# A change to a kernel

A Trainium2 kernel in Tile for eight cores. Each change is traced through the code before it is run; then its result is given, and at the end why.

## The inputs

From the reference program:

~~~python
D_MODEL = 1024
BATCH = 1
SEQ = 512
DEPTH = 1
N_MEM = 256
EPS = 1e-6
FOX_HEADS = 8
FOX_HEAD_DIM = 64
FOX_WIDTH = FOX_HEADS * FOX_HEAD_DIM
Q_BLOCK = 128
GDN_HEADS = 4
GDN_HEAD_DIM = 128
GDN_WIDTH = GDN_HEADS * GDN_HEAD_DIM
CONV_WIDTH = 4
CHUNK = 64
MIX_WIDTH = FOX_WIDTH + GDN_WIDTH
IN_PROJ_SIZES = (FOX_WIDTH, FOX_WIDTH, FOX_WIDTH, FOX_HEADS,
                 GDN_WIDTH, GDN_WIDTH, GDN_WIDTH, GDN_WIDTH, GDN_HEADS, GDN_HEADS)
IN_PROJ_WIDTH = sum(IN_PROJ_SIZES)
SPLIT_POINTS = tuple(np.cumsum(IN_PROJ_SIZES)[:-1].tolist())
MEM_HEADS = 4
MEM_HEAD_DIM = D_MODEL // MEM_HEADS
D_FF = 2816
FFN_RESIDUAL_WEIGHT = 0.5
kernel_name = 'hymba_fox_gdn_macaron_sandwich_memory'
~~~

The reference program's inputs, by name, type and shape, before any split over the cores:

~~~text
x: bfloat16 [1, 512, 1024]
mem: bfloat16 [1, 256, 1024]
ffn1_pre_norm: bfloat16 [1, 1024]
ffn1_w_gate: bfloat16 [1, 1024, 2816]
ffn1_w_up: bfloat16 [1, 1024, 2816]
ffn1_w_down: bfloat16 [1, 2816, 1024]
ffn1_post_norm: bfloat16 [1, 1024]
mix_pre_norm: bfloat16 [1, 1024]
w_in: bfloat16 [1, 1024, 3600]
fox_f_bias: bfloat16 [1, 8]
gdn_conv_w: bfloat16 [1, 4, 1536]
gdn_a_log: bfloat16 [1, 4]
gdn_dt_bias: bfloat16 [1, 4]
gdn_out_norm: bfloat16 [1, 128]
w_out: bfloat16 [1, 1024, 1024]
mix_post_norm: bfloat16 [1, 1024]
mem_pre_norm: bfloat16 [1, 1024]
mem_kv_norm: bfloat16 [1, 1024]
mem_w_q: bfloat16 [1, 1024, 1024]
mem_w_kv: bfloat16 [1, 1024, 2048]
mem_w_o: bfloat16 [1, 1024, 1024]
mem_post_norm: bfloat16 [1, 1024]
ffn2_pre_norm: bfloat16 [1, 1024]
ffn2_w_gate: bfloat16 [1, 1024, 2816]
ffn2_w_up: bfloat16 [1, 1024, 2816]
ffn2_w_down: bfloat16 [1, 2816, 1024]
ffn2_post_norm: bfloat16 [1, 1024]
~~~

## The kernel

This version passes the check below. Parts that the changes do not touch are left out, as marked.

~~~python
import ml_dtypes
import numpy as np
import concourse.bass as bass
from concourse import mybir
ALL = ("core_a", "core_b", "hbm")
G8 = [list(range(8))]
AF = mybir.ActivationFunctionType
OP = mybir.AluOpType
BF = mybir.dt.bfloat16
HF = mybir.dt.float16
I32 = mybir.dt.int32
F32 = mybir.dt.float32
EPS = 1e-6
NEG = -1e30
def input_shard_spec():
    return {
        "mem": (None, "hbm", None),
        "ffn1_w_gate": (None, None, ALL),
        "ffn1_w_up": (None, None, ALL),
        "ffn1_w_down": (None, ALL, None),
        "ffn2_w_gate": (None, None, ALL),
        "ffn2_w_up": (None, None, ALL),
        "ffn2_w_down": (None, ALL, None),
        "mem_w_q": (None, None, ("core_a", "core_b")),
        "mem_w_o": (None, ("core_a", "core_b"), None),
    }
TAGS = {'h0sq': 'vs', 'sqf0': 'sq', 'hq0': 'vs', 'qg0': 'pt1', 'nt0': 'pt2', 'hw0': 'pt1', 'mu0': 'mu', 'hgx0': 'LT', 'hing0': 'x0', 'na0_l': 'na_l', 'na0_r': 'na_r', 'nb0_l': 'na_l', 'nb0_r': 'nb_r', 'sqf1': 'sq', 'hq1': 'vs', 'qg1': 'pt1', 'nt1': 'pt2', 'hw1': 'pt1', 'mu1': 'mu', 'hgx1': 'LT', 'hing1': 'x0', 'na1_l': 'na_l', 'na1_r': 'na_r', 'nb1_l': 'na_l', 'nb1_r': 'nb_r', 'sqf2': 'sq', 'hq2': 'vs', 'qg2': 'pt1', 'nt2': 'pt2', 'hw2': 'pt1', 'mu2': 'mu', 'hgx2': 'LT', 'hing2': 'x0', 'na2_l': 'na_l', 'na2_r': 'na_r', 'nb2_l': 'na_l', 'nb2_r': 'nb_r', 'h0': 'h0', 'h1': 'p1_h', 'h2': 'h0', 'h3': 'p1_h',
# ... lines 28 to 115 left out
def _consts_f32():
    p = np.arange(128)[:, None]
    j = np.arange(128)[None, :]
    return np.concatenate([(p == j), (p <= j), np.ones((128, 128)), (p % 64 == j % 64)], 1).astype(np.float32)
def kernel(tc, ins, outs):
# ... lines 121 to 125 left out
    PE, V, A, P, SP = nc.tensor, nc.vector, nc.scalar, nc.gpsimd, nc.sync
    def mm(o, lhsT, rhs, start=True, stop=True, **k):
        return PE.matmul(o, lhsT, rhs, start=start, stop=stop, **k)
    from contextlib import ExitStack
    with ExitStack() as es:
        es.enter_context(tc.manual_schedule(engines={mybir.EngineType.Activation, mybir.EngineType.SP,
                                                     mybir.EngineType.Pool, mybir.EngineType.PE}))
# ... lines 133 to 135 left out
        def sb(shape, dt, name):
            return pool.tile(shape, dt, name=name, tag=TAGS.get(name, name))
        def pa(shape=(128, 512), dt=F32):
            return psA.tile(list(shape), dt, name="pa", tag="pa")
        def pb(shape=(128, 512), dt=F32):
            return psB.tile(list(shape), dt, name="pb", tag="pb")
# ... lines 142 to 147 left out
        SP.dma_start(out=grow0[:], in_=ins["ffn1_pre_norm"][0, :].rearrange("(b f) -> b f", f=128))
        cb = sb([128, cb_np.shape[1]], BF, "cb")
        SP.dma_start(out=cb[:], in_=cbt[:])
# ... lines 151 to 154 left out
        def C(n):
            o, w = offs[n]
            return cb[:, o:o + w]
        ident, ones = C("ident"), C("ones")
        id32, utri32, ones32 = cf[:, 0:128], cf[:, 128:256], cf[:, 256:384]
        pair32 = cf[:, 384:512]
        def ffn_weights(n):
            wg = sb([128, 8, 352], BF, f"wg{n}")
            wu = sb([128, 8, 352], BF, f"wu{n}")
            wd = sb([128, 3, 1024], BF, f"wd{n}")
            for h in range(2):
                for w, nm in ((wg, "gate"), (wu, "up")):
                    SP.dma_start(out=w[:, h * 4:h * 4 + 4, :],
                                 in_=ins[f"ffn{n}_w_{nm}"][0, h * 512:(h + 1) * 512, :].rearrange("(b p) n -> p b n", p=128))
            SP.dma_start(out=wd[:, 0:2, :], in_=ins[f"ffn{n}_w_down"][0, 0:256, :].rearrange("(b p) n -> p b n", p=128))
            SP.dma_start(out=wd[0:96, 2, :], in_=ins[f"ffn{n}_w_down"][0, 256:352, :])
            return wg, wu, wd
        w1 = ffn_weights(1)
        SP.dma_start(out=cf[:], in_=cft[:])
# ... lines 174 to 176 left out
        SP.dma_start(out=scal[:, 0:1], in_=ins["gdn_a_log"][0:1, bass.ds(hd, 1)].broadcast_to([128, 1]))
        SP.dma_start(out=scal[:, 1:2], in_=ins["gdn_dt_bias"][0:1, bass.ds(hd, 1)].broadcast_to([128, 1]))
        SP.dma_start(out=scal[:, 2:3], in_=ins["fox_f_bias"][0:1, bass.ds(pid, 1)].broadcast_to([128, 1]))
# ... lines 180 to 182 left out
        SP.dma_start(out=cw[:, 0, :], in_=cwv[bass.ds(hd * 128, 128), :])
        SP.dma_start(out=cw[:, 1, :], in_=cwv[bass.ds(hd * 128 + 512, 128), :])
        SP.dma_start(out=cw[0:64, 2, :], in_=cwv[bass.ds(pid * 64 + 1024, 64), :])
        SP.dma_start(out=cw[64:128, 2, :], in_=cwv[bass.ds(oth * 64 + 1024, 64), :])
        xo = sb([64, 1024], BF, "xo")
        SP.dma_start(out=xo[:], in_=ins["x"][0, bass.ds(pid * 64, 64), :])
        win = sb([128, 8, 643], BF, "win")
        sections = [(0, 64, pid * 64), (64, 64, pid * 64 + 512), (128, 128, hd * 128 + 1544),
                    (256, 128, hd * 128 + 2056), (384, 64, pid * 64 + 2568), (448, 64, oth * 64 + 2568),
# ... lines 192 to 194 left out
        for o, w, s in sections:
            SP.dma_start(out=win[:, :, o:o + w], in_=winv[:, :, bass.ds(s, w)])
        gon = sb([128, 64], BF, "gon")
        SP.dma_start(out=gon[:], in_=ins["gdn_out_norm"][0, bass.ds((pid % 2) * 64, 64)].unsqueeze(0).broadcast_to([128, 64]))
        g2row = sb([128, 512], BF, "g2row")
        for hf in range(2):
            SP.dma_start(out=g2row[hf * 64:(hf + 1) * 64, :],
                         in_=ins["ffn2_post_norm"][0:1, hf * 512:(hf + 1) * 512].broadcast_to([64, 512]))
        recv1 = sb([128, 4, 1024], HF, "recv1")
        recv2 = recv1[:].bitcast(BF)
        uT1 = sb([128, 8, 8, 64], HF, "uT1")
        uT2 = uT1
        mixr = sb([128, 8, 64], HF, "mixr")
        Gall = sb([128, 8, 8, 128], HF, "Gall")
        VOall = sb([128, 8, 1024], HF, "VOall")
        every = Gall[:].rearrange("p r b m -> p (r b m)").bitcast(BF)[:, 0:4096].rearrange("p (j r f) -> p j r f", j=2, r=8)
        cc = es.enter_context(tc.collective(
            replica_groups=G8, sems=22,
            shared_outs=[recv1[:], uT1[:], mixr[:], Gall[:], VOall[:]]))
        sems = list(cc.sems)
        def send(dst, src, acq, **k):
            s = sems.pop(0)
            inc = cc.remote_dma_broadcast_einops(dst, src, remote_sem=s, **k)
            cc.wait_inc(s, inc, acquire=[acq])
        def bc(ap, n):
            return ap.unsqueeze(2).broadcast_to([ap.shape[0], ap.shape[1], n])
        eps_t = sb([128, 1], F32, "eps_t")
# ... lines 222 to 224 left out
        def rstd_cols(ss, width, name):
            sh = list(ss.shape)
            l, r = sb(sh, F32, name + "_l"), sb(sh, F32, name + "_r")
            A.activation(l[:], ss, AF.Ln, bias=eps_t[0:sh[0], :], scale=1.0 / width)
            A.activation(r[:], l[:], AF.Exp, scale=-0.5)
            return r
        def lnexp():
            A.preload_act_table_set("natural_log_exp_and_others")
# ... lines 233 to 236 left out
        for _ in range(15):
            mm(wps[:], wz[:, 0:128], wz[:])
        def gain(n):
            i = gnames.index(n)
            return gcol[:, i * 8:i * 8 + 8]
        def busy(n, w=512):
            ps = pa()
            for _ in range(n):
                mm(ps[:, 0:w], wz[:, 0:128], wz[:, 0:w])
        u0 = sb([128, 8, 512], HF, "u0")
        junk0 = sb([128, 1024], BF, "junk0")
        junkv = sb([128, 1024], BF, "junkv")
        ea = sb([128, 1], F32, "ea")
        xsall = sb([128, 4, 1024], HF, "xs")
        xs = [xsall[:, i, :] for i in range(4)]
        with tc.manual_schedule(engines={mybir.EngineType.DVE, mybir.EngineType.Activation}):
            ss = [sb([128, 2], F32, f"xss{g}") for g in range(2)]
            for g in range(2):
                A.activation(junk0[:], xt[2 * g][:], AF.Square, accum_out=ss[g][:, 0:1])
                V.scalar_tensor_tensor(junkv[:], xt[2 * g + 1][:], 1.0, xt[2 * g + 1][:], OP.mult, OP.mult,
                                       accum_out=ss[g][:, 1:2])
            st = [rstd_cols(ss[g][:], 1024, f"xr{g}") for g in range(2)]
            for q in range(2):
# ... lines 260 to 264 left out
            g0ps = pa([128, 8], BF)
            PE.transpose(g0ps[:], grow0[:], ident[0:8, 0:8])
            g0col = sb([128, 8], F32, "g0col")
            V.tensor_copy(g0col[:], g0ps[:])
        tps = [pb([128, 2, 512], HF) for _ in range(2)] + [pa([128, 2, 512], HF) for _ in range(2)]
        for i in range(4):
            for b in range(8):
                PE.transpose(tps[b // 2][:, b % 2, i * 128:(i + 1) * 128], xs[i][:, b * 128:(b + 1) * 128], id16[:])
        busy(1)
        for t in (1, 0, 3, 2):
            for q in range(2):
                b = 2 * t + q
                if t % 2 == 0:
                    A.activation(u0[:, b, :], tps[t][:, q, :], AF.Copy, scale=g0col[:, b:b + 1])
                else:
                    V.tensor_scalar(u0[:, b, :], tps[t][:, q, :], g0col[:, b:b + 1], None, OP.mult)
        msz = [128, 128, 96]
        mt = sb([128, 1024], BF, "mt")
        SP.dma_start(out=mt[:], in_=ins["mem"][0, :, :])
        wkv = sb([128, 8, 512], BF, "wkv")
        wkvv = ins["mem_w_kv"][0, :, :].rearrange("(b p) n -> p b n", p=128)
        SP.dma_start(out=wkv[:, :, 0:256], in_=wkvv[:, :, bass.ds(hd * 256, 256)])
        wq = sb([128, 8, 256], BF, "wq")
        SP.dma_start(out=wq[:], in_=ins["mem_w_q"][0, :, :].rearrange("(b p) n -> p b n", p=128))
        def memstats():
            mss = sb([128, 1], F32, "mss")
            A.activation(junk0[:], mt[:], AF.Square, accum_out=mss[:])
            mr = rstd_cols(mss[:], 1024, "mr")
            ms = sb([128, 1024], HF, "ms")
            V.tensor_scalar(ms[:], mt[:], mr[:], None, OP.mult)
            mem_s.append(ms)
        mem_s = []
        def ffn(w, u_of, recv, n, hooks):
            wg, wu, wd = w
            A.preload_act_table(AF.Silu)
            acc = []
            for m in range(3):
                acc.append((pa(), pa()) if m < 2 else (pa(), pb()))
            order = (2, 0, 3, 1, 6, 7, 4, 5) if n == 1 else range(8)
            for bs, ms in [(order[:5], range(3))] + [(order[5:], (m,)) for m in range(3)]:
                for b in bs:
                    for m in ms:
                        for t in range(2):
                            mm(acc[m][t][0:msz[m], :], (wg, wu)[t][:, b, m * 128:m * 128 + msz[m]], u_of(b),
                               start=b == order[0], stop=b == order[7])
            aT = sb([128, 3, 512], HF if n == 1 else BF, f"aT{n}")
            for m in range(3):
                k = msz[m]
                s = sb([128, 512], HF, f"silu{n}{m}")
                A.activation(s[0:k, :], acc[m][0][0:k, :], AF.Silu)
                V.tensor_tensor(aT[0:k, m, :].rearrange("p (t s a) -> p s t a", t=4, s=8),
                                acc[m][1][0:k, :].rearrange("p (s t a) -> p s t a", t=4, s=8),
                                s[0:k, :].rearrange("p (s t a) -> p s t a", t=4, s=8), OP.mult)
            hooks.get("mid", lambda: None)()
            lnexp()
            fp = sb([128, 4, 1024], HF if n == 1 else BF, f"fp{n}")
            early = {}
            def down(t, hf, ms):
                for m in ms:
                    k = msz[m]
                    mm(early[t, hf][:], aT[0:k, m, t * 128:(t + 1) * 128], wd[0:k, m, hf * 512:(hf + 1) * 512],
                       start=m == 0, stop=m == 2)
            for t in range(2):
                for hf in range(2):
                    early[t, hf] = pa()
                    down(t, hf, (0, 1))
            for t in range(4):
                if t == 2:
                    hooks.get("down", lambda: None)()
                for hf in range(2):
                    if t < 2:
                        down(t, hf, (2,))
                    else:
                        early[t, hf] = pa()
                        down(t, hf, (0, 1, 2))
                    ps = early[t, hf]
                    if hf == 0:
                        A.activation(fp[:, t, 0:512], ps[:], AF.Copy)
                    else:
                        V.tensor_copy(fp[:, t, 512:1024], ps[:])
                if n == 1 and t == 3:
                    mem_s.append(fp)
                send(recv[:, t, :], fp[:, t, :], recv[:, t, :], rearrange="R (S a) f -> S (R a) f")
            hooks.get("end", lambda: None)()
        diag = sb([128, 12, 128], BF, "diag")
        cw32 = sb([128, 12], F32, "cw32")
        V.tensor_copy(cw32[:], cw[:].rearrange("p a b -> p (a b)"))
        for j in (1, 0, 2):
            for i in range(4):
                V.tensor_scalar(diag[:, j * 4 + i, :], ident, cw32[:, j * 4 + i:j * 4 + i + 1], None, OP.mult)
        pads = []
        for j in range(3):
            pad = sb([128, 515], HF, f"pad{j}")
            P.memset(pad[:, 0:3], 0.0)
            pads.append(pad)
        sc32 = sb([128, 3], F32, "sc32")
        V.tensor_copy(sc32[:], scal[:])
        A.activation(ea[:], sc32[:, 0:1], AF.Exp)
        gcol = sb([128, 64], F32, "gcol")
        G1 = sb([128, 3, 8], F32, "G1")
        G1X2 = sb([128, 3, 8], F32, "G1X2")
        G1SQ = sb([128, 3, 8], HF, "G1SQ")
        G12 = sb([128, 3, 8], F32, "G12")
        G2O = (16, 32, 56)
        h0 = sb([128, 8, 64], F32, "h0")
        h0sq = sb([128, 8, 64], BF, "h0sq")
        def gains():
            gps = pb([128, 64], BF)
            PE.transpose(gps[:], grow[:], ident[0:64, 0:64])
            V.tensor_copy(gcol[:], gps[:])
            V.tensor_scalar(G1[:, 0, :], gcol[:, 8:16], 0.5, None, OP.mult)
            V.tensor_copy(G1[:, 1, :], gcol[:, 24:32])
            V.tensor_copy(G1[:, 2, :], gcol[:, 48:56])
            V.tensor_scalar(G1X2[:], G1[:], 2.0, None, OP.mult)
            V.tensor_tensor(G1SQ[:], G1[:], G1[:], OP.mult)
            for k in range(3):
                V.tensor_tensor(G12[:, k, :], G1[:, k, :], gcol[:, G2O[k]:G2O[k] + 8], OP.mult)
        def own():
            xop = pb([128, 8, 64], BF)
            for b in range(8):
                PE.transpose(xop[:, b, :], xo[:, b * 128:(b + 1) * 128], ident[0:64, 0:64])
            A.activation(h0[:], xop[:], AF.Copy)
            A.activation(h0sq[:], h0[:], AF.Square)
        ffn(w1, lambda b: u0[:, b, :], recv1, 1, {"mid": gains, "down": lambda: (memstats(), own())})
        def bcm(ap, n):
            return ap.unsqueeze(1).broadcast_to([ap.shape[0], n, ap.shape[1]])
        def norms(k, f, hin, ssin, uT=None):
            with tc.manual_schedule(engines={mybir.EngineType.DVE, mybir.EngineType.Activation, mybir.EngineType.Pool, mybir.EngineType.PE, mybir.EngineType.SP}):
                hgx, hing = pre_in[k]
                H = (slice(0, 4), slice(4, 8))
                sqf = sb([128, 8, 64], BF, f"sqf{k}")
                hq = sb([128, 8, 64], BF, f"hq{k}")
                qg = sb([128, 8, 64], F32, f"qg{k}")
                for z in range(2):
                    A.activation(sqf[:, H[z]], f[z][:], AF.Square)
                    V.tensor_tensor(hq[:, H[z]], f[z][:], hgx[:, H[z]], OP.mult)
                    V.tensor_tensor(qg[:, H[z]], f[z][:], bc(G12[:, k, H[z]], 64), OP.mult)
                if k:
                    busy(1)
                ps = pa([128, 64])
                for b in range(8):
                    mm(ps[:], ones, sqf[:, b, :], start=b == 0, stop=b == 7)
                pq = pa([128, 2, 64])
                for b in range(8):
                    mm(pq[:, 0, :], G1SQ[:, k, b:b + 1].broadcast_to([128, 128]), sqf[:, b, :], start=b == 0, stop=b == 7)
                for b in range(8):
                    mm(pq[:, 1, :], ones, hq[:, b, :], start=b == 0, stop=b == 7)
                r = rstd_cols(ps[:], 1024, f"na{k}")
                for _ in range(3):
                    fill()
                if k:
                    busy((0, 6, 13)[k])
                ssh = sb([128, 64], F32, f"ssh{k}")
                V.tensor_tensor(ssh[:], pq[:, 0, :], r[:], OP.mult)
                V.tensor_tensor(ssh[:], ssh[:], pq[:, 1, :], OP.add)
                V.tensor_tensor(ssh[:], ssh[:], r[:], OP.mult)
                V.tensor_tensor(ssh[:], ssh[:], ssin[:], OP.add)
                V.tensor_scalar(ssh[:], ssh[:], 0.0, None, OP.max)
                r2 = rstd_cols(ssh[:], 1024, f"nb{k}")
                t = sb([128, 8, 64], F32, f"nt{k}")
                for E, o in ((P, slice(4, 8)), (V, slice(0, 4))):
                    E.tensor_tensor(t[:, o, :], qg[:, o, :], bcm(r[:], 4), OP.mult)
                    E.tensor_tensor(t[:, o, :], t[:, o, :], hing[:, o, :], OP.add)
                u = sb([128, 8, 64], HF, f"mu{k}")
                for j in range(4):
                    V.tensor_tensor(u[:, 2 * j:2 * j + 2, :], t[:, 2 * j:2 * j + 2, :], bcm(r2[:], 2), OP.mult)
                    if uT is not None:
                        send(uT[:, 2 * j:2 * j + 2, :, :], u[:, 2 * j:2 * j + 2, :], uT[:, 2 * j:2 * j + 2, :, :],
                             repeat="R p b t -> S p b R t")
            h = sb([128, 8, 64], F32, f"h{k + 1}")
            def residual():
                hw = sb([128, 8, 64], F32, f"hw{k}")
                for z in range(2):
                    V.tensor_tensor(hw[:, H[z]], f[z][:], bc(G1[:, k, H[z]], 64), OP.mult)
                V.tensor_tensor(hw[:], hw[:], bcm(r[:], 8), OP.mult)
                V.tensor_tensor(h[:], hw[:], hin, OP.add)
            return h, ssh, u, residual
        pre_in = {}
        def prepare(k, hin):
            hgx = sb([128, 8, 64], BF, f"hgx{k}")
            P.tensor_tensor(hgx[:], hin, bc(G1X2[:, k, :], 64), OP.mult)
            hing = sb([128, 8, 64], F32, f"hing{k}")
            P.tensor_tensor(hing[:], hin, bc(gcol[:, G2O[k]:G2O[k] + 8], 64), OP.mult)
            pre_in[k] = (hgx, hing)
        Gm = sb([128, 8, 128], HF, "Gm")
        VOm = sb([128, 1024], HF, "VOm")
        def memory():
            ms = mem_s[0]
            wqT = sb([128, 2, 1024], BF, "wqT")
            for d in range(2):
                tp = pa([128, 1024], BF)
                for b in range(8):
                    PE.transpose(tp[:, b * 128:(b + 1) * 128], wq[:, b, d * 128:(d + 1) * 128], ident)
                A.activation(wqT[:, d, :], tp[:], AF.Copy)
            mtp = pa([128, 8, 128], HF)
            for b in range(8):
                PE.transpose(mtp[:, b, :], ms[:, b * 128:(b + 1) * 128], id16[:])
            mT = sb([128, 8, 128], HF, "mT")
            V.tensor_tensor(mT[:], mtp[:], bc(gain("mem_kv_norm"), 128), OP.mult)
            yield
            kvp = pa([128, 4, 128])
            for j in range(4):
                for b in range(8):
                    mm(kvp[:, j, :], wkv[:, b, j * 128:(j + 1) * 128], mT[:, b, :], start=b == 0, stop=b == 7)
                if j != 2:
                    yield
            kvT = sb([128, 4, 128], HF, "kvT")
            A.activation(kvT[:], kvp[:], AF.Copy)
            yield
            evac = []
            for hf in range(2):
                ps = pa([128, 4, 128])
                for q in range(4):
                    b = hf * 4 + q
                    for d in range(2):
                        mm(ps[:, q, :], wqT[:, d, b * 128:(b + 1) * 128], kvT[:, d, :], start=d == 0, stop=d == 1)
                evac.append((Gm[:, hf * 4:hf * 4 + 4, :], ps[:], 1.0 / 16))
            for hf in range(2):
                ps = pa()
                for d in range(2):
                    mm(ps[:], kvT[:, 2 + d, :], wo[:, d, hf * 512:(hf + 1) * 512], start=d == 0, stop=d == 1)
                evac.append((VOm[:, hf * 512:(hf + 1) * 512], ps[:], 1.0))
            yield
            for o, p, sc in evac:
                A.activation(o, p, AF.Copy, scale=sc)
            yield
        hold0 = sb([1, 4], HF, "hold0")
        SP.dma_start(out=hold0[:], in_=mem_s[1][0:1, 3, 1020:1024])
        SP.dma_start(out=wkv[:, :, 256:512], in_=wkvv[:, :, bass.ds(hd * 256 + 1024, 256)])
        wo = sb([128, 2, 1024], BF, "wo")
        SP.dma_start(out=wo[:], in_=ins["mem_w_o"][0, :, :].rearrange("(b p) n -> p b n", p=128))
        filler = memory()
        def fill():
            next(filler, None)
        prepare(0, h0[:])
        fill()
        ss0p = pa([128, 64])
        for b in range(8):
            mm(ss0p[:], ones, h0sq[:, b, :], start=b == 0, stop=b == 7)
        ss0 = sb([128, 64], F32, "ss0")
        A.activation(ss0[:], ss0p[:], AF.Copy)
        f1 = [pb([128, 4, 64]) for _ in range(2)]
        for t in range(4):
            for b in range(8):
                mm(f1[b // 4][:, b % 4, t * 16:(t + 1) * 16], recv1[:, t, b * 128:(b + 1) * 128], C("sel"))
        h1, ss1, _, residual1 = norms(0, f1, h0[:], ss0, uT1)
        residual1()
        for _ in range(8):
            fill()
        send(Gall[:], Gm[:], Gall[:], repeat="R p b m -> S p R b m")
        send(VOall[:], VOm[:], VOall[:], repeat="R p f -> S p R f")
        tk = [pb([128, 2, 131]) for _ in range(2)]
        for i in range(4):
            for b in range(8):
                mm(tk[i // 2][:, i % 2, :], uT1[:, b, 2 * i:2 * i + 2, :].rearrange("p r t -> p (r t)"),
                   win[:, b, 512:643], start=b == 0, stop=b == 7)
        gx = sb([128, 12], F32, "gx")
        gab = sb([128, 12], F32, "gab")
        ge = sb([128, 12], F32, "ge")
        gl = sb([128, 12], F32, "gl")
        sp = sb([128, 12], F32, "sp")
        fv = sb([128, 4, 64], HF, "fv")
        zc = sb([128, 4, 64], F32, "zc")
        for h in range(2):
            o = 2 * h
            V.tensor_scalar(gx[:, o:o + 2], tk[h][:, :, 130], sc32[:, 1:2], None, OP.add)
            V.tensor_scalar(gx[:, 4 + o:6 + o], tk[h][:, :, 129], -1.0, None, OP.mult)
            V.tensor_scalar(gx[:, 8 + o:10 + o], tk[h][:, :, 128], sc32[:, 2:3], -1.0, OP.add, OP.mult)
        V.scalar_tensor_tensor(gab[:], gx[:], -1.0, gx[:], OP.mult, OP.max)
        A.activation(ge[:], gab[:], AF.Exp, scale=-1.0)
        A.activation(gl[:], ge[:], AF.Ln, bias=1.0)
        V.scalar_tensor_tensor(sp[:], gx[:], 0.0, gl[:], OP.max, OP.add)
# ... lines 537 to 544 left out
        ngc = sb([128, 4], F32, "ngc")
        fx = sb([128, 16], F32, "fx")
        glb = sb([128, 4], F32, "glb")
        nF = sb([128, 4], F32, "nF")
        pre_t = sb([128, 4], F32, "pre_t")
        nF3 = sb([128, 4, 3], BF, "nF3")
        ef = sb([128, 16], F32, "ef")
        DD = sb([128, 2, 4, 128], F32, "DD")
        D, Db = DD[:, 0], DD[:, 1]
        def decay(dst, col):
            dps = pa([128, 4, 128])
            for i in range(4):
                mm(dps[:, i, :], col[:, i:i + 1].broadcast_to([128, 128]), id32, start=True, stop=False)
                mm(dps[:, i, :], ident, C("m_sci"), start=False, stop=True)
                yield
            for i in range(4):
                A.activation(dst[:, i, :], dps[:, i, :], AF.Exp, bias=ngc[:, i:i + 1])
                if i % 2:
                    yield
        def cumsums():
            cps = pb([128, 2, 8])
            mm(cps[:, 0, :], utri32, g0[:])
            mm(cps[:, 1, :], ones32, g0[:])
            V.tensor_copy(gc[:], cps[:])
            V.tensor_scalar(ngc[:], gcum, -1.0, None, OP.mult)
            V.tensor_tensor(glb[:], gcum, sp[:, 4:8], OP.subtract)
            V.tensor_scalar(fx[:, 0:4], sp[:, 4:8], -1.0, None, OP.mult)
            V.tensor_copy(fx[:, 4:8], gcum)
            V.tensor_tensor(fx[:, 8:12], gtot, gcum, OP.subtract)
            V.tensor_copy(fx[:, 12:16], gtot)
            P.tensor_copy(nF[:, 0:1], gc[:, 0, 4:5])
            P.tensor_copy(pre_t[:, 1:2], gc[:, 1, 4:5])
            P.tensor_tensor(pre_t[:, 2:3], pre_t[:, 1:2], gc[:, 1, 5:6], OP.add)
            P.tensor_tensor(pre_t[:, 3:4], pre_t[:, 2:3], gc[:, 1, 6:7], OP.add)
            P.tensor_tensor(nF[:, 1:4], gc[:, 0, 5:8], pre_t[:, 1:4], OP.add)
            for z in range(3):
                P.tensor_copy(nF3[:, :, z], nF[:])
                if z < 2:
                    P.tensor_tensor(nF[:], nF[:], nF3[:, :, z], OP.subtract)
        tiles = [(256, 128), (128, 128), (384, 128), (0, 128)]
        prj = [pa() for _ in range(3)]
        for b in range(8):
            for (o, w), ps in zip(tiles, prj):
                mm(ps[0:w, :], win[:, b, o:o + w], uT1[:, b, :, :], start=b == 0, stop=b == 7)
            if b == 3:
                cumsums()
            if b == 6:
                A.activation(ef[:], fx[:], AF.Exp)
        A.preload_act_table(AF.Silu)
        prj.append(pa())
        for b in range(8):
            mm(prj[3][:], win[:, b, 0:128], uT1[:, b, :, :], start=b == 0, stop=b == 7)
        frp = pb([3, 512])
        for j in range(4):
            mm(frp[:, j * 128:(j + 1) * 128], nF3[:, j, :], ident)
        A.activation(pads[1][:, 3:515], prj[0][:], AF.Copy)
        V.tensor_copy(pads[0][:, 3:515], prj[1][:])
        A.activation(pads[2][:, 3:515], prj[2][:], AF.Copy)
        F3 = sb([3, 512], BF, "F3")
        A.activation(F3[:], frp[:], AF.Copy)
        fq = sb([64, 512], HF, "fq")
        fk = sb([64, 512], HF, "fk")
        V.tensor_scalar(fq[:], prj[3][0:64, :], 0.125, None, OP.mult)
        A.activation(fk[:], prj[3][64:128, :], AF.Copy)
        hold = sb([1, 4], HF, "hold")
        SP.dma_start(out=hold[:], in_=pads[0][0:1, 511:515])
        wov = ins["w_out"][0, :, :].rearrange("(t r p) n -> t p r n", t=2, p=64)
        wouts = []
        for g, nm in enumerate(("woutA", "woutB")):
            w = sb([128, 4, 1024], BF, nm)
            SP.dma_start(out=w[0:64, :, :], in_=wov[1][:, g * 4:g * 4 + 4, :])
            SP.dma_start(out=w[64:128, :, :], in_=wov[0][:, g * 4:g * 4 + 4, :])
            wouts.append(w)
        w2 = ffn_weights(2)
        def conv(j):
            ps = pa([128, 4, 128])
            for c in range(4):
                for i in range(4):
                    mm(ps[:, c, :], pads[j][:, i + 128 * c:i + 128 * c + 128], diag[:, j * 4 + i, :],
                       start=i == 0, stop=i == 3)
            return ps
        prs, dgs, scores = [], [], {}
        def fox_mm(i):
            n = (i + 1) * 128
            ps = pa()
            qs = fq[:, i * 128:n]
            if i:
                mm(ps[:, 0:n - 128], qs, fk[:, 0:n - 128], start=True, stop=False)
                mm(ps[:, 0:n - 128], ones[0:3, :], F3[:, 0:n - 128], start=False, stop=True)
            mm(ps[:, n - 128:n], qs, fk[:, n - 128:n], start=True, stop=False)
            mm(ps[:, n - 128:n], ones[0:3, :], F3[:, n - 128:n], start=False, stop=False)
            mm(ps[:, n - 128:n], ident, C("m_qk"), start=False, stop=True)
            scores[i] = (ps, None)
        def fox_max(i, ps):
            n = (i + 1) * 128
            nm = sb([128, 1], F32, f"nm{i}")
            V.tensor_reduce(nm[:], ps[:, 0:n], mybir.AxisListType.X, OP.max, negate=True)
            scores[i] = (ps, nm)
            prs.append(sb([128, 512], HF, f"pr{i}"))
            dgs.append((sb([128, 128], HF, f"dg{i}"), sb([128, 1], F32, f"rs{i}"), sb([128, 1], F32, f"ri{i}")))
        def fox_exp(i):
            n = (i + 1) * 128
            ps, nm = scores[i]
            A.activation(prs[i][:, 0:n], ps[:, 0:n], AF.Exp, bias=nm[:], accum_out=dgs[i][1][:])
        def fox_dg(i):
            dg, rs, ri = dgs[i]
            V.reciprocal(ri[:], rs[:])
            V.tensor_scalar(dg[:], ident, ri[:], None, OP.mult)
        qkt = sb([128, 2, 4, 128], HF, "qkt")
        vs = sb([128, 4, 128], HF, "vs")
        sz = sb([128, 4, 64], F32, "sz")
        ssq = sb([128, 8], F32, "ssq")
        ckp = conv(1)
        A.activation(qkt[:, 1], ckp[:], AF.Silu)
        A.activation(sz[:], zc[:], AF.Silu)
        for i in range(4):
            V.scalar_tensor_tensor(junkv[:, 0:128], qkt[:, 1, i, :], 1.0, qkt[:, 1, i, :], OP.mult, OP.mult,
                                   accum_out=ssq[:, 4 + i:5 + i])
        cqp = conv(0)
        A.activation(qkt[:, 0], cqp[:], AF.Silu)
        for i in range(4):
            V.scalar_tensor_tensor(junkv[:, 0:128], qkt[:, 0, i, :], 1.0, qkt[:, 0, i, :], OP.mult, OP.mult,
                                   accum_out=ssq[:, i:i + 1])
        cvp = conv(2)
        A.activation(vs[:], cvp[:], AF.Silu)
        lnexp()
        rr = sb([128, 8], F32, "rr_r")
        rl = sb([128, 8], F32, "rr_l")
        A.activation(rl[:], ssq[:], AF.Ln, bias=eps_t[:])
        A.activation(rr[:, 4:8], rl[:, 4:8], AF.Exp, scale=-0.5)
        fox_mm(0)
        for _ in decay(Db, glb):
            pass
        fox_mm(1)
        def m4(n, k=4):
            return C(n).unsqueeze(1).broadcast_to([128, k, 128])
# ... lines 681 to 683 left out
        def tr4(dst, src, eng):
            ps = pb([128, 4, 128], HF)
            for i in range(4):
                PE.transpose(ps[:, i, :], src[:, i, :], id16[:])
            copy(eng, dst, ps[:])
        def copy(eng, dst, src):
            if eng is A:
                A.activation(dst, src, AF.Copy)
            else:
                V.tensor_copy(dst, src)
        XTf = [None, None]
        def inverse(g):
            E = (V, A)[g]
            def mm2(o, terms):
                for i in range(2):
                    for n, (lt, rh) in enumerate(terms):
                        mm(o[:, i, :], lt[:, i, :], ident if rh is None else rh[:, i, :],
                           start=n == 0, stop=n == len(terms) - 1)
            def t2(n):
                return sb([128, 2, 128], HF, f"{n}_{g}")
            def both(xt, x):
                return pa([128, 2, 2, 128])
            ps = pb([128, 2, 128], HF)
            for i in range(2):
                PE.transpose(ps[:, i, :], NT[g][:, i, :], id16[:])
            N = t2("N")
            copy(E, N[:], ps[:])
            X, XT = t2("X0"), t2("XT0")
            V.tensor_tensor(X[:], m4("ident", 2), N[:], OP.add)
            V.tensor_tensor(XT[:], m4("ident", 2), NT[g][:], OP.add)
            yield
            ps = pa([128, 2, 2, 128])
# ... lines 716 to 725 left out
            def half(terms, old, n):
                ps = pa([128, 2, 128])
                acc = E is A
                mm2(ps, terms[:1] + (terms[1:] if acc else []))
                o = t2(n)
                if acc:
                    A.activation(o[:], ps[:], AF.Copy)
                else:
                    V.tensor_tensor(o[:], old[:], ps[:], OP.add)
                return o
            for n, F in (("1", N2), ("2", N4)):
                Xn = half([(XT, F), (XT, None)], X, "X" + n)
                yield
                XT = half([(F, XT), (X, None)], XT, "XT" + n)
                X = Xn
                yield
            for b in (8, 16, 32, 64):
                ps = pa([128, 2, 128])
                mm2(ps, [(MT[b, g], X)])
                Y = t2(f"Y{b}")
# ... lines 746 to 750 left out
                XT = half([(Y, XT), (X, None)], XT, f"XT_{b}")
                if b != 64:
                    X = Xn
# ... lines 754 to 757 left out
            W = t2("WTn")
            if E is A:
                A.activation(W[:], ps[:], AF.Copy, scale=-1.0)
            else:
                V.tensor_scalar(W[:], ps[:], -1.0, None, OP.mult)
            XTf[g] = (XT, W)
# ... lines 764 to 771 left out
        def scales():
            A.activation(rrq[:], rl[:, 0:4], AF.Exp, scale=-0.5)
            V.tensor_tensor(f1c[:, 4:8], rr[:, 4:8], ef[:, 0:4], OP.mult)
            V.tensor_tensor(f1c[:, 8:12], f1c[:, 4:8], ef[:, 4:8], OP.mult)
            V.tensor_tensor(f1c[:, 12:16], rr[:, 4:8], ef[:, 8:12], OP.mult)
            V.tensor_scalar(f1c[:, 16:20], rrq[:], float(128.0 ** -0.5), None, OP.mult)
            V.tensor_tensor(f1c[:, 0:4], f1c[:, 16:20], ef[:, 4:8], OP.mult)
            for i in range(4):
                P.tensor_scalar(kbg[:, i, :], qkt[:, 1, i, :], f1c[:, 8 + i:9 + i], None, OP.mult)
            for i in range(4):
                P.tensor_scalar(vbt[:, i, :], vs[:, i, :], ef[:, i:i + 1], None, OP.mult)
            for i in range(4):
                P.tensor_scalar(ktl[:, i, :], qkt[:, 1, i, :], f1c[:, 12 + i:13 + i], None, OP.mult)
            P.tensor_tensor(zg[:], sz[:], gon[:].unsqueeze(1).broadcast_to([128, 4, 64]), OP.mult)
        def early():
# ... lines 787 to 798 left out
            for j in range(4):
                c = slice(j * 128, j * 128 + 128)
                mm(ps[:, c], fq[:, 384:512], fk[:, c], start=True, stop=False)
                mm(ps[:, c], ones[0:3, :], F3[:, c], start=False, stop=j < 3)
                if j == 3:
                    mm(ps[:, c], ident, C("m_qk"), start=False, stop=True)
                if j % 2:
                    fox_dg(1 + j // 2)
# ... lines 807 to 818 left out
        def fox():
            fo = pb([64, 512])
            for i in range(4):
                n = (i + 1) * 128
# ... lines 823 to 826 left out
                pT = sb([128, 512], HF, f"pT{i}")
                copy(A if i == 1 else V, pT[:, 0:n], pt[:, 0:n])
                yield
                for j in range(i + 1):
# ... lines 831 to 835 left out
        def qside():
            tr4(qhT, qh, A)
            yield
            tr4(qeT, qe, V)
            yield
            kq = pa([128, 4, 128])
            for i in range(4):
                mm(kq[:, i, :], khT[:, i, :], qhT[:, i, :])
            V.tensor_tensor(atT[:], kq[:], D, OP.mult)
            yield
        atT = sb([128, 4, 128], HF, "atT")
        def chain(*gs):
            for g in gs:
                yield from g
        side = chain(early(), qside(), fox())
        live = [inverse(0), inverse(1)]
        with tc.manual_schedule(engines={mybir.EngineType.DVE, mybir.EngineType.Activation, mybir.EngineType.Pool, mybir.EngineType.PE, mybir.EngineType.SP}):
# ... lines 853 to 855 left out
            LT = sb([128, 4, 128], HF, "LT")
            NT = [sb([128, 2, 128], HF, f"NT{g}") for g in range(2)]
            MT = {}
            ktp = [pb([128, 2, 128], HF) for _ in range(2)]
            for g in range(2):
                for i in range(2):
                    PE.transpose(ktp[g][:, i, :], kk2[:, 2 * g + i, :], id16[:])
                copy(V, khT[:, 2 * g:2 * g + 2, :], ktp[g][:])
            for g in range(2):
# ... lines 865 to 879 left out
            while live:
# ... lines 881 to 883 left out
                turn += 1
                busy(1, 512 if turn < 4 else 256)
                next(side, None)
            S32, Sb = None, None
            def finish(i, ot):
                oss = sb([128, 1], F32, f"oss{i}")
                A.activation(junk0[:, 0:128], ot[:], AF.Square, accum_out=oss[:])
                r = rstd_cols(oss[:], 128, f"or{i}")
                om = sb([128, 64], HF, f"om{i}")
                V.scalar_tensor_tensor(om[:], ot[:, 0:64], r[:], zg[:, i, :], OP.mult, OP.mult)
                oms.append(om)
            oms = []
            prev = None
            for i in range(4):
# ... lines 898 to 902 left out
                vn = sb([128, 128], HF, f"vn{i}")
                A.activation(vn[:], up[:], AF.Copy)
                if i < 3:
                    sp_ = pa([128, 128])
# ... lines 907 to 909 left out
                    if i == 0:
                        V.tensor_copy(Sbn[:], sp_[:])
                        V.tensor_copy(Sn[:], sp_[:])
                    else:
                        V.scalar_tensor_tensor(Sbn[:], S32[:], ef[:, 12 + i:13 + i], sp_[:], OP.mult, OP.add)
                        V.scalar_tensor_tensor(Sn[:], S32[:], ef[:, 12 + i:13 + i], sp_[:], OP.mult, OP.add)
                ot = pa([128, 128])
                if i:
# ... lines 918 to 928 left out
            for _ in side:
                pass
            op = pb([64, 4, 128], HF)
            for i in range(4):
                if i == 3:
                    busy(3)
                PE.transpose(op[:, i, :], oms[i][:], id16[:])
            V.tensor_copy(mixTf[0:64, :], op[:].rearrange("p a b -> p (a b)"))
            send(mixr[0:64, :, :], mixT[0:64, :, :], mixr[0:64, :, :], rearrange="R p S t -> S p R t")
        prepare(1, h1[:])
        busy(3)
        f2 = [pb([128, 4, 64]) for _ in range(2)]
        for b in range(8):
            for r in range(8):
# ... lines 943 to 958 left out
        for e in range(2):
            V.tensor_reduce(nmx[:, e:e + 1], scp[e][:], mybir.AxisListType.X, OP.max, negate=True)
        for e in range(2):
            A.activation(pm[:, e * 256:(e + 1) * 256], scp[e][:], AF.Exp, bias=nmx[:, e:e + 1], accum_out=rsm[:, e:e + 1])
            V.reciprocal(rim[:, e:e + 1], rsm[:, e:e + 1])
            V.tensor_scalar(dgm[:, e, :], ident, rim[:, e:e + 1], None, OP.mult)
        for e in range(2):
            ptm = pa([128, 2, 2, 64])
# ... lines 967 to 972 left out
        busy(2)
        f3 = [pb([128, 4, 64]) for _ in range(2)]
        for b in range(8):
            for n, r in enumerate((0, 1, 4, 5, 2, 3, 6, 7)):
                head, mh = r // 2, r % 2
                mm(f3[b // 4][:, b % 4, :], VOall[:, r, b * 128:(b + 1) * 128], pTm[:, (head % 2) * 2 + mh, head // 2, :],
                   start=n == 0, stop=n == 7)
        h3, _, _, residual3 = norms(2, f3, h2[:], ss2, uT2)
        residual3()
        h3t = sb([128, 512], F32, "h3t")
        def last_res():
            tp = pb([128, 512])
            for q in range(4):
                for hf in range(2):
                    mm(tp[hf * 64:(hf + 1) * 64, q * 128:(q + 1) * 128], h3[:, hf * 4 + q, :], id32)
            A.activation(h3t[:], tp[:], AF.Copy)
        ffn(w2, lambda b: uT2[:, b, :, :], recv2, 2, {"end": last_res})
        fps = pa()
        so = offs["selt"][0]
        for t in range(4):
            for hf in range(2):
                mm(fps[hf * 64:(hf + 1) * 64, :], cb[:, so + t * 64:so + (t + 1) * 64],
                   recv2[:, t, hf * 512:(hf + 1) * 512], start=t == 0, stop=t == 3)
        fss = sb([128, 1], F32, "fss")
        A.activation(junk0[:, 0:512], fps[:], AF.Square, accum_out=fss[:])
        yg = sb([128, 512], F32, "yt0")
        V.tensor_tensor(yg[:], fps[:], g2row[:], OP.mult)
        fst = pb([128, 1])
        mm(fst[:], pair32, fss[:])
        fl = sb([128, 1], F32, "fl")
        rh = sb([128, 1], F32, "rh")
        A.activation(fl[:], fst[:], AF.Ln, bias=eps_t[:], scale=1.0 / 1024)
        A.activation(rh[:], fl[:], AF.Exp, scale=-0.5, bias=lnhalf[:])
        y = sb([128, 512], BF, "y")
        for j in range(2):
            s = slice(j * 256, (j + 1) * 256)
            V.scalar_tensor_tensor(y[:, s], yg[:, s], rh[:], h3t[:, s], OP.mult, OP.add)
            send(every[:, j], y[:, s], every[:, j], repeat="R p f -> S p R f")
            for hf in range(2):
                (SP, A)[hf].dma_start(
                    out=out[0, :, hf * 512 + j * 256:hf * 512 + (j + 1) * 256].rearrange("(r p) f -> p r f", p=64),
                    in_=every[hf * 64:(hf + 1) * 64, j])
~~~

## The check

Each version is built for the chip and then run in the instruction-level simulator with its race detector on. The run must end, and the outputs must be finite and agree with the reference within bounds. A version can fail by a data race, a semaphore race, a deadlock, NaN or inf, wrong values, a read of memory that it has not written, or a refusal by the build. The simulator fills memory that was never written with NaN and refuses most reads of bytes that still belong to an earlier tile. Tile gives a tile its slot at its first write; tiles of one tag take their slots in the order in which the code first writes them, while other ready work may be reordered; a deadlock over slots is found when the kernel is built. The race detector takes semaphore waits and drains, with what follows from them, as order. Queue order serves between TensorE's matmuls and transposes, except in the row-tile case below; on another engine it does not order a compute instruction's write after an earlier compute instruction's read, whatever the distance. It also counts as data races, when nothing orders them, two engines on one PSUM bank and 32-partition quadrant, reads included; two matmuls from different row tiles of one tiling mode into one bank and quadrant; and two Pool instructions in which different Q7 cores both read or both write the same 16 partitions, the cores being counted from each operand's start partition. A wait on an engine's compute instruction covers its earlier compute instructions. Most reads of SBUF or PSUM bytes last written under another tensor's name are refused, padding included.

## Change 1, to the kernel above

~~~diff
--- before.py
+++ after.py
@@ -338,7 +338,13 @@
                         early[t, hf] = pa()
                         down(t, hf, (0, 1, 2))
                     ps = early[t, hf]
-                    if hf == 0:
+                    if t == 3 and hf == 1:
+                        A.activation(fp[:, t, 512:768], ps[:, 0:256], AF.Copy)
+                        V.tensor_copy(fp[:, t, 768:1024], ps[:, 256:512])
+                    elif t == 3:
+                        A.activation(fp[:, t, 0:256], ps[:, 0:256], AF.Copy)
+                        V.tensor_copy(fp[:, t, 256:512], ps[:, 256:512])
+                    elif hf == 0:
                         A.activation(fp[:, t, 0:512], ps[:], AF.Copy)
                     else:
                         V.tensor_copy(fp[:, t, 512:1024], ps[:])
@@ -398,6 +404,9 @@
                 for z in range(2):
                     A.activation(sqf[:, H[z]], f[z][:], AF.Square)
                     V.tensor_tensor(hq[:, H[z]], f[z][:], hgx[:, H[z]], OP.mult)
+                    if k:
+                        V.tensor_tensor(qg[:, H[z]], f[z][:], bc(G12[:, k, H[z]], 64), OP.mult)
+                for z in range(0 if k else 2):
                     V.tensor_tensor(qg[:, H[z]], f[z][:], bc(G12[:, k, H[z]], 64), OP.mult)
                 if k:
                     busy(1)
@@ -433,6 +442,7 @@
                              repeat="R p b t -> S p b R t")
             h = sb([128, 8, 64], F32, f"h{k + 1}")
             def residual():
+              with tc.manual_schedule(engines={mybir.EngineType.DVE, mybir.EngineType.Activation, mybir.EngineType.Pool, mybir.EngineType.PE, mybir.EngineType.SP}):
                 hw = sb([128, 8, 64], F32, f"hw{k}")
                 for z in range(2):
                     V.tensor_tensor(hw[:, H[z]], f[z][:], bc(G1[:, k, H[z]], 64), OP.mult)
@@ -462,14 +472,16 @@
             mT = sb([128, 8, 128], HF, "mT")
             V.tensor_tensor(mT[:], mtp[:], bc(gain("mem_kv_norm"), 128), OP.mult)
             yield
-            kvp = pa([128, 4, 128])
+            kvp = [pa([128, 2, 128]) for _ in range(2)]
+            kvT = sb([128, 4, 128], HF, "kvT")
             for j in range(4):
                 for b in range(8):
-                    mm(kvp[:, j, :], wkv[:, b, j * 128:(j + 1) * 128], mT[:, b, :], start=b == 0, stop=b == 7)
+                    mm(kvp[j // 2][:, j % 2, :], wkv[:, b, j * 128:(j + 1) * 128], mT[:, b, :], start=b == 0, stop=b == 7)
+                if j == 1:
+                    A.activation(kvT[:, 0:2], kvp[0][:], AF.Copy)
                 if j != 2:
                     yield
-            kvT = sb([128, 4, 128], HF, "kvT")
-            A.activation(kvT[:], kvp[:], AF.Copy)
+            A.activation(kvT[:, 2:4], kvp[1][:], AF.Copy)
             yield
             evac = []
             for hf in range(2):
@@ -513,6 +525,13 @@
             fill()
         send(Gall[:], Gm[:], Gall[:], repeat="R p b m -> S p R b m")
         send(VOall[:], VOm[:], VOall[:], repeat="R p f -> S p R f")
+        tiles = [(256, 128), (128, 128), (384, 128), (0, 128)]
+        prj = [pa() for _ in range(3)]
+        def proj(bs):
+            for b in bs:
+                for (o, w), ps in zip(tiles, prj):
+                    mm(ps[0:w, :], win[:, b, o:o + w], uT1[:, b, :, :], start=b == 0, stop=b == 7)
+        proj(range(4))
         tk = [pb([128, 2, 131]) for _ in range(2)]
         for i in range(4):
             for b in range(8):
@@ -581,27 +600,18 @@
                 P.tensor_copy(nF3[:, :, z], nF[:])
                 if z < 2:
                     P.tensor_tensor(nF[:], nF[:], nF3[:, :, z], OP.subtract)
-        tiles = [(256, 128), (128, 128), (384, 128), (0, 128)]
-        prj = [pa() for _ in range(3)]
-        for b in range(8):
-            for (o, w), ps in zip(tiles, prj):
-                mm(ps[0:w, :], win[:, b, o:o + w], uT1[:, b, :, :], start=b == 0, stop=b == 7)
-            if b == 3:
-                cumsums()
-            if b == 6:
-                A.activation(ef[:], fx[:], AF.Exp)
-        A.preload_act_table(AF.Silu)
+        proj(range(4, 8))
+        A.activation(pads[1][:, 3:515], prj[0][:], AF.Copy)
         prj.append(pa())
         for b in range(8):
             mm(prj[3][:], win[:, b, 0:128], uT1[:, b, :, :], start=b == 0, stop=b == 7)
-        frp = pb([3, 512])
-        for j in range(4):
-            mm(frp[:, j * 128:(j + 1) * 128], nF3[:, j, :], ident)
-        A.activation(pads[1][:, 3:515], prj[0][:], AF.Copy)
+            if b == 1:
+                cumsums()
+        A.activation(ef[:], fx[:], AF.Exp)
+        A.preload_act_table(AF.Silu)
         V.tensor_copy(pads[0][:, 3:515], prj[1][:])
         A.activation(pads[2][:, 3:515], prj[2][:], AF.Copy)
         F3 = sb([3, 512], BF, "F3")
-        A.activation(F3[:], frp[:], AF.Copy)
         fq = sb([64, 512], HF, "fq")
         fk = sb([64, 512], HF, "fk")
         V.tensor_scalar(fq[:], prj[3][0:64, :], 0.125, None, OP.mult)
@@ -655,7 +665,11 @@
         sz = sb([128, 4, 64], F32, "sz")
         ssq = sb([128, 8], F32, "ssq")
         ckp = conv(1)
+        frp = pb([3, 512])
+        for j in range(4):
+            mm(frp[:, j * 128:(j + 1) * 128], nF3[:, j, :], ident)
         A.activation(qkt[:, 1], ckp[:], AF.Silu)
+        A.activation(F3[:], frp[:], AF.Copy)
         A.activation(sz[:], zc[:], AF.Silu)
         for i in range(4):
             V.scalar_tensor_tensor(junkv[:, 0:128], qkt[:, 1, i, :], 1.0, qkt[:, 1, i, :], OP.mult, OP.mult,
@@ -993,12 +1007,15 @@
             for hf in range(2):
                 mm(fps[hf * 64:(hf + 1) * 64, :], cb[:, so + t * 64:so + (t + 1) * 64],
                    recv2[:, t, hf * 512:(hf + 1) * 512], start=t == 0, stop=t == 3)
-        fss = sb([128, 1], F32, "fss")
-        A.activation(junk0[:, 0:512], fps[:], AF.Square, accum_out=fss[:])
+        fss = [sb([128, 1], F32, f"fss{j}") for j in range(2)]
         yg = sb([128, 512], F32, "yt0")
-        V.tensor_tensor(yg[:], fps[:], g2row[:], OP.mult)
+        with tc.manual_schedule(engines={mybir.EngineType.DVE, mybir.EngineType.Activation, mybir.EngineType.Pool, mybir.EngineType.PE, mybir.EngineType.SP}):
+            A.activation(junk0[:, 0:320], fps[:, 0:320], AF.Square, accum_out=fss[0][:])
+            V.scalar_tensor_tensor(junkv[:, 0:192], fps[:, 320:512], 1.0, fps[:, 320:512], OP.mult, OP.mult, accum_out=fss[1][:])
+            V.tensor_tensor(yg[:], fps[:], g2row[:], OP.mult)
         fst = pb([128, 1])
-        mm(fst[:], pair32, fss[:])
+        for j in range(2):
+            mm(fst[:], pair32, fss[j][:], start=j == 0, stop=j == 1)
         fl = sb([128, 1], F32, "fl")
         rh = sb([128, 1], F32, "rh")
         A.activation(fl[:], fst[:], AF.Ln, bias=eps_t[:], scale=1.0 / 1024)
~~~

### Trace

1. Hunks in order.
   - (a) `ffn`: for t == 3, both halves of `ps` (one `pa` bank each) are evacuated by A (columns 0:256) and V (256:512) into `fp[:, 3, ...]`.
   - (b) `norms`: for k = 0, the `qg` products move out of the first z loop into a second one; for k > 0 they stay.
   - (c) `residual` gains a `manual_schedule` block.
   - (d) `memory`: `kvp` becomes two `pa` tiles, and `kvT` is copied in two halves.
   - (e) `tiles`, `prj` and a helper `proj` move ahead of `tk`, with b = 0..3 done there.
   - (f) The rest is `proj(range(4, 8))`. The `pads[1]` copy is earlier, `cumsums` sits inside the `prj[3]` loop, and the `ef` Exp comes after it.
   - (g) `frp` and the `F3` copy move after `conv(1)`.
   - (h) Tail: `fss` becomes two [128,1] tiles, with squares split 320/192 between A and V, and `pair32` matmuls accumulate two terms.

2. Hunk (a). For t = 3, hf = 0, A writes `fp[:, 3, 0:256]` from `ps[:, 0:256]` and V writes 256:512. For hf = 1 the targets are 512:768 and 768:1024. All 1024 columns are written once. Could the two readers collide on the bank? Both touch the same bank on all four quadrants, and the Trainium skill's PSUM page counts read against read as a collision. Tile tracks bank overlap between two engines within a tensor and serializes the pair, so V waits on A's semaphore. The `send` and `hold0` (row 3, columns 1020:1024) read `fp` afterwards through tracked dependencies. This place holds.

3. Hunk (b). At k = 0 the first loop skips `qg`, and `range(2)` then fills `H[0]` and `H[1]`. At k = 1 and k = 2 the first loop does it and `range(0)` does nothing. `qg` is complete before `t[:, o, :]` reads it in every case.

4. Hunk (c). `hw{k}` and `qg{k}` share tag `pt1`. Does fixed order on V trap the slot? The last reads of `qg` are the products into `t`, on Pool and V, all issued before `residual()` is called. The release therefore needs nothing from `residual`. It does not hang on the printed calls; the call for k = 1 is left out.

5. Hunk (d), by fill.
   - The first fill ends after `mT`.
   - Inside `norms(0)`, after `r`, three fills follow: j = 0; then j = 1 with `A.activation(kvT[:, 0:2], kvp[0][:], AF.Copy)`; then j = 2 and 3 together.
   - The next fill copies `kvT[:, 2:4]`.

   `kvp[j // 2][:, j % 2, :]` gives tile 0 columns 0, 1 and tile 1 columns 0, 1, which match the halves. Each j is a complete start/stop group, so clearing bits by a later start in that bank does not hurt a finished sum.

   `kvp[1]` gets its slot at j = 2. By then `ps` has been read by `rstd_cols`, `pq` may still be live, and `kvp[0]` needs only A's copy, queued after `r`. Nothing there waits on a later PE instruction.

   The `kvT` readers use indices d and 2 + d after both halves are written. Whether `kvT` shares a tag with a live tile lies in the partly omitted TAGS, so that is left open.

6. Hunk (e). `proj` closes over `tiles` and `prj`. At the first call, b = 0..3, three tiles each get start at b = 0. The second call, b = 4..7, has stop at b = 7. `prj` still has three entries then, because `prj.append(pa())` comes after it, so `zip` covers offsets 256, 128 and 384.

   Does anything clear the open groups' bits between the calls? The matmuls between go to `tk`, in psB tiles, which are other banks, and two live tiles never share a bank. `uT1[:, b, :, :]` for b = 0..3 was acquired by the sends j = 0 and 1. Three `pa` slots are held longer, but the printed lines between need only `pb`. Lines 537–544 are left out, so nothing is claimed about them.

7. Hunk (f). `cumsums` at b == 1 of the `prj[3]` loop writes `cps`, a `pb` tile, which waits for a `tk` release by readers issued earlier. `fx` is complete before `A.activation(ef[:], fx[:], AF.Exp)`, and the Silu preload comes after that Exp. The old b == 3 and b == 6 calls are gone, with no second issue. The early `pads[1]` copy reads `prj[0]` after its stop at b = 7.

8. Hunk (g). `nF3` is finished on Pool inside `cumsums`, before `frp`. `F3` is written by A after the `qkt[:, 1]` Silu. Its first reader is `fox_mm(0)`, after `lnexp()`, and so later in the code. Copy under the Silu table is covered, since the Trainium skill's ScalarE page lists copy as filler in every set. No unwritten read appears.

9. Hunk (h), the matmul. `mm(fst[:], pair32, fss[j][:], start=j == 0, stop=j == 1)` accumulates two fp32 products into one column with correct flags. `fss[0]` and `fss[1]` are separately named tiles, each written by its own accumulator output.

10. Hunk (h), operands. The new V instruction is `V.scalar_tensor_tensor(junkv[:, 0:192], fps[:, 320:512], 1.0, fps[:, 320:512], OP.mult, OP.mult, accum_out=fss[1][:])`. Where does `fps` live? `fps = pa()`, and `pa` allocates from `psA`, whose tiles take matmul outputs, so `fps` is PSUM. Both tensor inputs are therefore PSUM.

    The Trainium skill's PSUM page states that a VectorE instruction may take at most one PSUM tensor input, and that on trn2 a second one is read as zeros without an error. The listed exceptions are pointer scalars and the MATCH pairs, and neither applies.

    Other printed V instructions pair PSUM with SBUF: `acc[m][1]` with `s`, `ot` with `zg`, `sp_` with `S32`. The two-input squares elsewhere (`xt`, `qkt`) read SBUF. The rule is first broken here.

11. Following the value. The product is (fps × 1.0) × 0 = 0 for all 192 columns, so `fss[1]` = 0 on every partition. `fss[0]` holds 320 of 512 columns. `pair32` adds the two halves p and p + 64, so `fst` holds 640 of 1024 squares, about 0.625 of the sum. `rh` is then about 1/sqrt(0.625) = 1.26 times too large. `y = yg * rh + h3t` scales the half-weighted FFN term by 1.26. That is an error of about a quarter of the branch, finite and on every element, far above bf16 rounding.

12. Bank order in the same hunk: A reads `fps`, then V reads it twice. The bank tracking puts a wait on A before V. No race is found.

13. Weighing. Schedules, slots and accumulation groups close on the printed lines, apart from the tag table. The certain fault is the double PSUM operand at the tail. It raises no error by the skill and corrupts the final norm. A build check that refuses such an operand is the alternative. A simulator that reads both operands faithfully would let the version pass, and the tuned 320/192 split hints at a version that was measured. By the stated rule the forecast is wrong values.

Verdict before the run: it gives wrong values (chance of passing: 36 in 100).

### Result

The version was refused by the build.

~~~text
AssertionError: scalar_tensor_tensor: in0 and in1 cannot both be in PSUM; an instruction reads at most one non-scalar input from PSUM (copy one to SBUF first)
~~~

## Trying a fix

Step 10 already found this fault: `fps = pa()` is PSUM, and it is both `in0` and `in1` of the `scalar_tensor_tensor` into `junkv[:, 0:192]`. The build refuses the pair, so the zeros of step 11 are never computed. One operand has to come from SBUF; `yg` can hold it before its own product is written.

~~~diff
--- before.py
+++ after.py
@@ -1012,5 +1012,6 @@
         with tc.manual_schedule(engines={mybir.EngineType.DVE, mybir.EngineType.Activation, mybir.EngineType.Pool, mybir.EngineType.PE, mybir.EngineType.SP}):
             A.activation(junk0[:, 0:320], fps[:, 0:320], AF.Square, accum_out=fss[0][:])
-            V.scalar_tensor_tensor(junkv[:, 0:192], fps[:, 320:512], 1.0, fps[:, 320:512], OP.mult, OP.mult, accum_out=fss[1][:])
+            V.tensor_copy(yg[:, 320:512], fps[:, 320:512])
+            V.scalar_tensor_tensor(junkv[:, 0:192], yg[:, 320:512], 1.0, fps[:, 320:512], OP.mult, OP.mult, accum_out=fss[1][:])
             V.tensor_tensor(yg[:], fps[:], g2row[:], OP.mult)
         fst = pb([128, 1])
~~~

The square now reads `yg` from SBUF and `fps` from PSUM, and the fp32 copy loses nothing. The product into `yg` comes afterwards in the fixed V order, and the tracked dependency makes it wait for the read. No tile is added. The refusal came before any run, so a slot deadlock from the earlier writes of `kvT` or `prj`, whose tags or readers are partly left out, could still show. That risk is moderate. Chance of passing: 83 in 100.

The patched version passed the check.

The patched version passed the check; it was not run on a chip. The patch cures the fault and keeps the 320/192 split, the two `fss` tiles and both `pair32` products. It gives up a little: one more V instruction, and `V.tensor_tensor(yg[:], ...)` now has to follow the square's read of `yg`. Squaring all 512 columns on A, as before the change, would also meet the rule, but it would take back the split. Hunks (a) to (g) were run only together, so the pass does not test each of them alone.

## Why change 1 failed

A VectorE instruction reads at most one non-scalar input from PSUM. The builder asserts this limit while the instruction is being created, and it is the rule that step 10 cites. Naming one tensor twice does not make it one input. Before the change, A squared all 512 columns of `fps`, with a single PSUM input, and V's product took `g2row` from SBUF.

On a chip. The build refuses this version, so no program exists and nothing reaches a chip.

The trace in hindsight. Step 10 found the right line and the right rule; the error is in steps 11 and 13. Step 11, "Following the value", took the kernel past the build and computed the effect of a zeroed operand. It assumed, without checking, that the skill's "read as zeros" also describes how this check fails. Step 13 set aside "A build check that refuses such an operand" and also allowed a pass because "the tuned 320/192 split hints at a version that was measured", which is no evidence of legality. The instruction names both operands statically as slices of `fps`, so the builder can see the breach, and the check builds each version before it runs it and counts a refusal by the build as a failure.

The arithmetic (320 of 512 columns, 640 of 1024, about 1.26) is consistent but never came into play. The trace named no second fault, and the patched version passes with hunks (a) to (g) in place.

To carry over. When a change adds a VectorE instruction with two tensor inputs, check where both live: at most one may be in PSUM, and one PSUM slice passed as in0 and in1 counts as two. A per-partition scalar operand does not count. Where that is visible in the operands themselves, forecast a refusal by the build before wrong values.
